# A change to a kernel

A Trainium2 kernel in raw Bass. Each change is traced through the code before it is run; then its result is given, and at the end why.

## The inputs

From the reference program:

~~~python
D_MODEL = 2048
BATCH = 1
SEQ = 256
DEPTH = 1
HEAD_DIM = 64
N_HEADS_SWA = 16
N_KV_SWA = 2
N_HEADS_FOX = 16
WINDOW = 128
BLOCK = 128
D_FF = 5632
CONV_WIDTH = 3
EPS = 1e-6
D_SWA = N_HEADS_SWA * HEAD_DIM
D_KV_SWA = N_KV_SWA * HEAD_DIM
D_FOX = N_HEADS_FOX * HEAD_DIM
D_MIX = D_SWA + D_FOX
D_IN = D_SWA + 2 * D_KV_SWA + 3 * D_FOX + N_HEADS_FOX
HEAD_DIM_2 = 128
DIL_PATTERNS = ((128, 1), (512, 4), (2048, 16))
A_HEADS_PER_GROUP = 4
A_HEADS = A_HEADS_PER_GROUP * len(DIL_PATTERNS)
A_OUT = A_HEADS_PER_GROUP * HEAD_DIM_2
B_HEADS = 8
B_WIDTH = B_HEADS * HEAD_DIM_2
MOBA_BLOCK = 256
MOBA_TOPK = 3
MOBA_CHUNK = 32
N_HEADS_TOTAL = A_HEADS + B_HEADS
N_BUCKETS = 32
MAX_DISTANCE = 2048
D_FF_2 = 4 * D_MODEL
SCALE = HEAD_DIM_2 ** -0.5
A_QKV = 3 * A_HEADS * HEAD_DIM_2
B_QKV = 3 * B_WIDTH
IN_WIDTH = A_QKV + B_QKV + 2 * D_MODEL
_drawn_inputs = setup_inputs
def setup_inputs(seed=0):
    out = dict(first_inputs(seed))
    for name, value in second_inputs(seed + 1).items():
        if name != "x":
            out[name + "_2"] = value
    return out
def setup_inputs(seed=0):
    import zlib
    import numpy as np
    out = dict(_drawn_inputs(seed))
    spreads = {}
    factors = {'conv_b': 3.313,
     'g_mix_2': 8.0,
     'q_norm_a_2': 8.0,
     'k_norm_a_2': 8.0,
     'q_norm_b_2': 8.0,
     'k_norm_b_2': 8.0,
     'g_mlp_2': 4.324}
    for name, (base, spread) in spreads.items():
        noise = np.random.default_rng([zlib.crc32(name.encode()), seed]).standard_normal(out[name].shape)
        drawn = base * np.exp(spread * noise) if base else spread * noise
        out[name] = __import__('jax').numpy.asarray(drawn.astype(out[name].dtype))
    for name, factor in factors.items():
        out[name] = (out[name] * factor).astype(out[name].dtype)
    return out
~~~

## The kernel

This version passes the check below. Parts that the changes do not touch are left out, as marked.

~~~python
from contextlib import ExitStack
import numpy as np
import concourse.bass as bass
from concourse import mybir
F32 = mybir.dt.float32
F32R = mybir.dt.float32r
ALU = mybir.AluOpType
ACT = mybir.ActivationFunctionType
AX = mybir.AxisListType
P = 128
T = 256
D = 2048
KT = D // P
EPS = 1e-6
BIG = 1e30
LOWEST = -3e38
HD1 = 64
# ... lines 18 to 23 left out
CHUNKS1 = (16, 16, 12)
HD2 = 128
A_HEADS = 12
A_SLOTS = 4
# ... lines 28 to 33 left out
N_DIST = 384
# ... lines 35 to 37 left out
AHEAD = 3
WIDE = 3
PV = {}
_at = 0
for _name, _n in (("pre_mix", KT), ("grp", KT), ("post_mix", KT), ("pre_ffn", KT), ("post_ffn", KT),
                  ("g_mix2", KT), ("g_mlp2", KT), ("qa", 1), ("ka", 1), ("qb", 1), ("kb", 1),
                  ("bf", 1), ("sinks", N_SWA), ("conv", 2 * F1T * 4)):
    PV[_name] = _at
    _at += _n
N_PV = _at
CS = {}
_at = 0
for _name, _n in (("ident", P), ("ones", P), ("triu", P), ("causal", T), ("window", T),
                  ("lhs_swa", T), ("rhs_swa", T), ("slope", 8), ("pick", 8), ("mA", 1), ("cA", 1),
                  ("mB", 1), ("cB", 1), ("sgn", 1)):
    CS[_name] = _at
    _at += _n
N_CS = _at
class Stage:
    def __init__(self, name, iters, units, blocks, mtiles, prev):
        self.name, self.iters, self.units, self.blocks, self.mtiles = name, iters, units, blocks, mtiles
# ... lines 59 to 64 left out
        self.prev = prev
        if prev:
            prev.next = self
# ... lines 68 to 74 stand in the diff
        return it * self.units + (self.ubase + k)
# ... lines 76 to 79 left out
    def splits(self, p):
        until = self.start[p] // self.blocks + AHEAD if p < self.nm - 1 else self.units - 1 + AHEAD
        before = self.start[p - 1] // self.blocks + AHEAD if p else AHEAD - 1
        return range(before + 1, until + 1)
# ... lines 84 to 100 left out
class Chain:
    def __init__(self, eng, sem, per, index):
        self.eng, self.sem, self.per, self.base, self.n = eng, sem, per, index * per, 0
    def __call__(self, ins):
        ins.then_inc(self.sem, 1)
        self.n += 1
        self.eng.wait_ge(self.sem, self.base + self.n)
    def end(self):
        assert self.n == self.per, (self.n, self.per)
def build(nc, dram, out):
    stages = make_stages()
    ST = {s.name: s for s in stages}
    pv_d, cs_d = dram["pv"], dram["cs"]
    xT_d = dram["xT"].rearrange("(k p) t -> p k t", p=P)
    out_d = out.rearrange("(k p) t -> p k t", p=P)
    bias_rows = nc.dram_tensor("bias_rows", [A_HEADS + B_HEADS, N_DIST], F32).ap()
    ctx = ExitStack()
    with ctx:
        def sb(name, shape, dt=F32):
            return ctx.enter_context(nc.sbuf_tensor(name, shape, dt))
        def sem(name):
            return ctx.enter_context(nc.semaphore(name))
# ... lines 123 to 127 left out
        hS = sb("hS", [P, KT, 2 * T], F32R)
        aS = sb("aS", [P, KT, 2 * T], F32R)
        pv = sb("pv", [P, N_PV])
        cs = sb("cs", [P, N_CS])
# ... lines 132 to 134 left out
        vT = sb("vT", [P, T])
        tmp = sb("tmp", [P, 2, T])
        bias5 = sb("bias5", [P, 5, T])
        sq = sb("sq", [P, 2 * T])
        sq2 = sb("sq2", [P, T])
        acc = sb("acc", [P, 2, T])
        rsb = sb("rsb", [P, 2, T])
        og = sb("og", [P, 2, T])
        ms = sb("ms", [P, 8])
        rs = sb("rs", [P, 8])
        ms5 = sb("ms5", [P, 5, 4])
        rs5 = sb("rs5", [P, 5, 4])
        nhalf = sb("nhalf", [P, 4])
# ... lines 148 to 159 left out
        q_swa, q_fox, k_fox, k_swa, r_swa, r_fox, l_fox, b_fox = (hb(i) for i in range(8))
        qk = [hb(2 * s, 2 * T) for s in range(5)]
        ub = [heads[:, i * 258:(i + 1) * 258] for i in range(4)]
        cv = [heads[:, 4 * 258 + i * T:4 * 258 + (i + 1) * T] for i in range(4)]
# ... lines 164 to 167 left out
        ones = cs[:, CS["ones"]:CS["ones"] + P]
# ... lines 169 to 171 left out
        def par(name, k=0, n=1):
            o = PV[name]
            if isinstance(k, int):
                return pv[:, o + k:o + k + n]
            return pv[:, bass.ds(k + o, n)]
        G = [ctx.enter_context(nc.psum_tensor(f"G{i}", [P, 512], F32)) for i in range(2)]
        SB = [ctx.enter_context(nc.psum_tensor(f"SB{i}", [P, 512], F32)) for i in range(5)]
        MB = ctx.enter_context(nc.psum_tensor("MB", [P, 512], F32))
        landed = [sem(f"landed{i}") for i in range(RAW_SLOTS)]
        hi_done, lo_done = sem("hi_done"), sem("lo_done")
# ... lines 182 to 187 stand in the diff
        bias_in = [sem(f"bias_in{i}") for i in range(5)]
# ... lines 189 to 191 left out
        h_ready = sem("h_ready")
        a_ready = sem("a_ready")
        a_hi = sem("a_hi")
        h_hi = sem("h_hi")
        og_done = sem("og_done")
        nfold = sem("norm_fold")
        nsq, nsum, nms, npow, nbc, ncopy = (sem(f"norm_{n}") for n in ("sq", "sum", "ms", "pow", "bc", "copy"))
# ... lines 199 to 201 left out
        smax_c, pre_c, z_c = sem("smax_c"), sem("pre_c"), sem("z_c")
        lf_mm, lf_copy, c_mm, c_done = sem("lf_mm"), sem("lf_copy"), sem("c_mm"), sem("c_done")
        S2, E2, R2, N2, T2, TC2, O2 = (sem(n) for n in ("S2", "E2", "R2", "N2", "T2", "TC2", "O2"))
        NM2, hn_sq, hn_mm, hn_v, hn_ms, hn_pow, hn_bc, hn_done = (
# ... lines 206 to 237 stand in the diff
            return SB[p] if is_wide(st, it) and p in (2, 3) else G[st.bank(p)]
        def wait_x(eng, n, j):
            if n == 0:
                eng.wait_ge(x_in[j], 16)
            elif j == 3:
# ... lines 243 to 274 stand in the diff
                    ("Q2", 8, 0), ("B1", 8, 0), ("S1", 9, 0), ("N2", 10, 0), ("Q3", 11, 0),
                    ("B2", 11, 0), ("S2", 12, 0), ("DA", 13, 0), ("N3", 13, 0), ("B3", 14, 0), ("Q4", 14, 0), ("TA", 14, 0),
                    ("S3", 0, 1), ("OA", 0, 1), ("D3", 1, 1), ("N4", 1, 1), ("B4", 2, 1), ("T3", 2, 1),
# ... lines 278 to 288 stand in the diff
            def body(it, first, last):
# ... lines 290 to 306 left out
                    step(name, n - 1)
# ... lines 308 to 318 stand in the diff
                    slot = (2 * (st.ubase + k) + half) % RAW_SLOTS
                    a, b = (0, st.half) if half == 0 else (st.half, st.blocks)
                    if not (isinstance(it, int) and 2 * st.u(it, k) + half < RAW_SLOTS):
                        sp.wait_ge(lo_done, h - (RAW_SLOTS - 1))
                    row = it * st.units + k
                    src = dram[st.name]
                    src = src[row] if isinstance(row, int) else src[bass.ds(row, 1)].rearrange("a p c -> (a p) c")
# ... lines 326 to 357 left out
            for m in range(KT):
                sp.wait_ge(x_done, m + 1)
                sp.dma_start(out_d[:, m, :], x[:, m, :]).then_inc(stored, 16)
# ... lines 361 to 367 stand in the diff
            A_BASE[f"up1_{c}"] = n_a
# ... lines 369 to 371 left out
        for c in range(F2T // KT):
# ... lines 373 to 379 stand in the diff
        @block.tensor
        def _(pe):
            def mm(o, w, m, start, stop):
                return pe.matmul(o, w, m, start=start, stop=stop, skip_group_check=False)
            def wide_start(st):
                for p in range(2):
                    if st.g(0, p) > 1:
# ... lines 387 to 393 stand in the diff
                        slot = (st.ubase + k) % W_SLOTS
# ... lines 395 to 403 left out
                        else:
                            one = mm(bank[:, T:], l_w, act[:, 0:T], False, False)
                            mm(bank[:, :], h_w, act, False, True).then_inc(mt_done, 1)
                            if p:
                                one.then_inc(unit_used, 1)
            def mtile(st, it, p, last):
# ... lines 410 to 425 stand in the diff
                    if within in (0, st.half):
                        pe.wait_ge(lo_done, 2 * st.u(it, k) + (1 if within == 0 else 2))
                    if p == 0 and st.name in FILL and FILL[st.name] is not None:
                        pe.wait_ge(h_ready, KT * FILL[st.name] + kk + 1)
# ... lines 430 to 438 left out
                    else:
                        one = mm(acc_bank[:, T:], l_w, act[:, 0:T], False, False)
                        end = mm(acc_bank[:, :], h_w, act, False, True)
# ... lines 442 to 454 stand in the diff
                for c in range(2):
                    end = mm(SB[1][:, c * P:(c + 1) * P], rs[:, c:c + 1].to_broadcast([P, P]), ident, True, True)
                end.then_inc(nbc, 1)
# ... lines 458 to 475 left out
            def step(name, it):
                if name == "P1":
                    pe.wait_ge(rows_in_sb, 1)
                    pe.wait_ge(ev_done, ST["pre"].g(0, 1) + 1)
                    for c in range(2):
# ... lines 481 to 487 stand in the diff
                    end.then_inc(lf_mm, 1)
                elif name == "P3":
# ... lines 490 to 550 left out
                elif name[0] == "O":
# ... lines 552 to 555 left out
                    for s in ss:
                        mm(MB[:, 0:T], vN[:, s, 0, :], probsT[s][:, 0:T], s == ss[0], False)
                        end = mm(MB[:, P:T], vN[:, s, 1, :], probsT[s][:, T:T + P], False, s == ss[-1])
                    end.then_inc(O2, 1)
# ... lines 560 to 566 stand in the diff
                       tab[0:N_BUCKETS + 4, A_HEADS + B_HEADS:], True, True).then_inc(rows_ps, 1)
                ST_NOW[0] = st.name
                run_stage(pe, st, step, mtile)
        @block.scalar
        def _(act):
            def split(st, it, k):
                slot = (st.ubase + k) % W_SLOTS
                u = st.u(it, k)
                if w0(u - W_SLOTS + 1) and not (isinstance(it, int) and u < W_SLOTS):
                    act.wait_ge(unit_used, u - W_SLOTS + 1)
                for half in range(2):
                    h0 = 2 * (st.ubase + k) + half
                    a, b = (0, st.half) if half == 0 else (st.half, st.blocks)
                    act.wait_ge(landed[h0 % RAW_SLOTS],
                                16 * (h0 // RAW_SLOTS + 1) + it * (16 * 2 * st.units // RAW_SLOTS))
                    act.activation(whi[:, slot, a * P:b * P], raw[:, h0 % RAW_SLOTS, 0:(b - a) * P],
                                   ACT.Copy).then_inc(hi_done, 1)
            def splits(st, it, p, last):
                for v in st.splits(p):
                    if v < st.units:
                        split(st, it, v)
                    elif not last:
                        split(st, it + 1, v - st.units)
                    elif st.next:
                        split(st.next, 0, v - st.units)
            def mtile(st, it, p, last):
# ... lines 593 to 601 stand in the diff
                    act.wait_ge(ev_done, g - 1)
                scale = HD1 ** -0.5 if st.name == "in1" and p < 2 else 1.0
                act.activation(tmp[:, st.bank(p), :], accumulator(st, it, p)[:, T:], ACT.Copy, scale=scale).then_inc(tmp_done, 1)
# ... lines 605 to 619 stand in the diff
# ... lines 620 to 630 left out
            def step(name, it):
                if name[0] == "Y":
# ... lines 633 to 641 left out
                    act.activation(sq2[:, :], tile_of(x if stage == "out2" else y, m), ACT.Square).then_inc(sqy, 1)
# ... lines 643 to 648 stand in the diff
                elif name == "V":
                    act.wait_ge(v_mm, it + 2)
                    act.activation(vN[:, 1, :, :].rearrange("p a b -> p (a b)"), SB[4][:, 0:T], ACT.Copy).then_inc(v_copy, 1)
# ... lines 652 to 663 left out
# ... lines 664 to 670 stand in the diff
                    act.activation(tile_of(aS, 8 * b + it)[:, 0:T], og[:, b, :], ACT.Copy).then_inc(a_hi, 1)
# ... lines 672 to 696 left out
                elif name[0] == "O":
                    b, ss = GROUP[name[1]]
# ... lines 699 to 733 stand in the diff
                    act.activation(bias5[0:A_HEADS + B_HEADS, :, :].rearrange("h a b -> h (a b)")[:, 0:N_DIST],
                                   SB[4][0:A_HEADS + B_HEADS, 0:N_DIST], ACT.Copy).then_inc(rows_in_sb, 1)
# ... lines 736 to 738 left out
        def _(dve):
            def split(st, it, k):
                slot = (st.ubase + k) % W_SLOTS
                for half in range(2):
                    h0 = 2 * (st.ubase + k) + half
                    a, b = (0, st.half) if half == 0 else (st.half, st.blocks)
                    dve.wait_ge(hi_done, 2 * st.u(it, k) + half + 1)
                    dve.tensor_tensor(wlo[:, slot, a * P:b * P], raw[:, h0 % RAW_SLOTS, 0:(b - a) * P],
                                      whi[:, slot, a * P:b * P].bitcast(F32), ALU.subtract).then_inc(lo_done, 1)
            def splits(st, it, p, last):
                for v in st.splits(p):
                    if v < st.units:
                        split(st, it, v)
                    elif not last:
                        split(st, it + 1, v - st.units)
                    elif st.next:
# ... lines 755 to 765 stand in the diff
            def read_out(st, it, p):
                g = st.g(it, p)
                A = accumulator(st, it, p)[:, 0:T]
                B = tmp[:, st.bank(p), :]
# ... lines 770 to 795 stand in the diff
# ... lines 796 to 800 left out
                    if p % 2:
# ... lines 802 to 808 stand in the diff
                    if c == 0:
                        add_to(tile_of(y, m))
                    else:
# ... lines 812 to 814 left out
# ... lines 815 to 824 stand in the diff
# ... lines 825 to 831 left out
                elif name == "out2" or name[:3] == "dn2":
# ... lines 833 to 835 left out
# ... lines 836 to 842 stand in the diff
                dve.memset(carrier[:, i:i + 1], 0.0)
            def logits(s, mask, bank):
# ... lines 845 to 847 left out
# ... lines 848 to 854 stand in the diff
                    dve.wait_ge(c_mm, 1)
                    dve.tensor_scalar(l_fox, SB[4][:, 0:T], cst("mA"), cst("cA"), ALU.mult, ALU.add)
                    dve.tensor_scalar(b_fox, SB[4][:, 0:T], cst("mB"), cst("cB"), ALU.mult, ALU.add).then_inc(c_done, 1)
# ... lines 858 to 911 left out
                elif name[0] == "F" and st[:3] == "up1":
                    p = int(name[1])
                    c0 = int(st[4])
                    first = 2 * sum(CHUNKS1[:c0])
                    i = first + it * 4 + p
                    c = Chain(dve, u_c, 3, i)
                    def w(k):
                        return par("conv", (it * 4 + (first + p)) * 4 + k)
# ... lines 920 to 926 stand in the diff
                    c.end()
# ... lines 928 to 934 stand in the diff
# ... lines 935 to 977 left out
                elif name[0] == "O":
                    b, ss = GROUP[name[1]]
                    q = 3 * it + b
                    dst = tile_of(aS, it if b == 0 else A_SLOTS + 2 * it + b - 1)
# ... lines 982 to 1021 stand in the diff
            dve.tensor_scalar(gqs[:, 1:2], par("qb"), HD2 ** -0.5, None, ALU.mult)
            dve.memset(acc[:, :, :], 0.0).then_inc(prep, 1)
            dve.wait_ge(prep, 1)
            n_memset = 1
# ... lines 1026 to 1038 stand in the diff
                    if st.name == "out1":
                        dve.wait_ge(ncopy, 3)
# ... lines 1041 to 1052 left out
        def _(pool):
            pool.memset(nhalf[:, :], -0.5).then_inc(r_half, 1)
# ... lines 1055 to 1060 stand in the diff
                    if name[0] == "N":
# ... lines 1062 to 1064 left out
                elif name[0] == "Y":
                    i = it * 4 + (int(name[1]) + KT * {"out1": 0, last1: 1, "out2": 2}[st])
                    pool.wait_ge(sqy, i + 1)
# ... lines 1068 to 1073 stand in the diff
                    j = sum(CHUNKS1[:c0]) + it * 2 + p // 2
                    dst = tile_of(aS, it * 2 + p // 2)
# ... lines 1076 to 1079 left out
                    pool.wait_ge(u_used, j + 1)
                    pool.tensor_copy(dst[:, 0:T], o).then_inc(u_done, 1)
                    pool.wait_ge(u_done, j + 1)
# ... lines 1083 to 1093 stand in the diff
def rel_bucket(d):
# ... lines 1095 to 1204 left out
def kernel(**inputs):
# ... lines 1206 to 1209 left out
    dram = {n: nc.dram_tensor(f"in_{n}", v.shape, F32, kind="ExternalInput").ap() for n, v in arrays.items()}
# ... lines 1211 to 1214 left out
~~~

## The check

Each version is built for the chip and then run in the instruction-level simulator with its race detector on. The run must end, and the outputs must be finite and agree with the reference within bounds. A version can fail by a data race, a semaphore race, a deadlock, NaN or inf, wrong values, a read of memory that it has not written, or a refusal by the build. The simulator fills memory that was never written with NaN and refuses most reads of bytes that still belong to an earlier tile.

## Change 1, to the kernel above

~~~diff
--- before.py
+++ after.py
@@ -68,7 +68,9 @@
         self.next = None
         self.bank0 = (prev.bank0 + prev.nm * (1 if prev.nm % 2 else 0)) % 2 if prev else 0
         self.half = (blocks + 1) // 2
-        self.wide = name in ("pre", "up1_0", "in2", "up2_0")
+        self.wide = name in ("up1_0", "in2", "up2_0")
+        self.scaled = {"pre": 3, "in1": 4, "in2": 15, "mix2": 2}.get(name, 4 if name[:3] == "up2" else 0)
+        self.sbase = prev.sbase + prev.iters * prev.scaled if prev else 0
     def g(self, it, p):
         return it * self.nm + (self.gbase + p)
     def u(self, it, k):
@@ -182,6 +184,7 @@
         unit_used = sem("unit_used")
         mt_done = sem("mt_done")
         tmp_done = sem("tmp_done")
+        summed = sem("summed")
         ev_done = sem("ev_done")
         const_in, masks_in = sem("const_in"), sem("masks_in")
         x_in = [sem(f"x_in{j}") for j in range(4)]
@@ -206,32 +209,34 @@
             sem(n) for n in ("NM2", "hn_sq", "hn_mm", "hn_v", "hn_ms", "hn_pow", "hn_bc", "hn_done"))
         A2c, B2c = sem("A2c"), sem("B2c")
         y_c, sqy, sqa, yg = sem("y_c"), sem("sqy"), sem("sqa"), sem("yg")
-        u_c, gelu_done, u_used, u_done = sem("u_c"), sem("gelu_done"), sem("u_used"), sem("u_done")
+        u_scaled, u_c, gelu_done, u_used, u_done = sem("u_scaled"), sem("u_c"), sem("gelu_done"), sem("u_used"), sem("u_done")
         r_done = sem("r_done")
         sig_in, sig_done, mix_c = sem("sig_in"), sem("sig_done"), sem("mix_c")
         mixed_done = sem("mixed_done")
         x_c, bx, bx_pool = sem("x_c"), sem("bx"), sem("bx_pool")
         x_done = sem("x_done")
         stored = sem("stored")
-        NORM_BEFORE = {"pre": (0,), "out1": (1, 2), "up1_0": (3, 4), "in2": (5, 6), "up2_0": (7,)}
+        NORM_BEFORE = {"out1": (1, 2), "up1_0": (3,), "in2": (5,)}
+        NORM_IN = {"pre": 0, "up1_0": 4, "in2": 6, "up2_0": 7}
+        GAIN = {0: "pre_mix", 1: "pre_ffn", 2: "g_mix2", 4: "g_mlp2"}
         FILL = {"pre": 0, "up1_0": 1, "in2": 2, "out2": 3, "up2_0": 4}
-        FILL_NORM = {0: 0, 1: 4, 2: 6, 4: 7}
-        OG_BASE = {0: 0, 1: 2 * KT, 2: 3 * KT, 4: 4 * KT}
         ACC_DONE = {0: (nfold, 5), 4: (nfold, 10), 6: (nfold, 15), 1: (o_acc, 16), 2: (o_acc, 16), 3: (sqa, KT), 5: (sqa, 2 * KT), 7: (sqa, 3 * KT)}
         AHI2 = 16 + A_SLOTS + B_HEADS
         GROUP = {"A": (0, (0, 1, 2)), "3": (1, (3,)), "4": (2, (4,))}
         ST_NOW = [None, None, None, None]
         r_half = sem("r_half")
-        scaled_tiles = [og[:, 0, :], og[:, 1, :], sq[:, 0:T], sq[:, T:]]
         def tile_of(tensor, i):
             if isinstance(i, int):
                 return tensor[:, i, :]
             return tensor[:, bass.ds(i, 1), :].rearrange("p a t -> p (a t)")
-        SPLIT_LATER = (f"dn1_{len(CHUNKS1) - 1}", "mix2", "out2")
+        SPLIT_LATER = (f"dn1_{len(CHUNKS1) - 1}", "mix2")
         def splits_when(st, it, p, last):
             if last and p == st.nm - 1 and st.name in SPLIT_LATER:
                 return "later"
             return "after" if is_wide(st, it) and p == WIDE - 1 and st.nm > WIDE else "before"
+        def input_of(st, p):
+            on_a = st.name == "out1" or st.name[:3] in ("dn1", "up2") or (st.name == "mix2" and p >= 2)
+            return aS if on_a else hS
         def is_wide(st, it):
             return st.wide and isinstance(it, int) and it == 0
         def accumulator(st, it, p):
@@ -243,32 +248,25 @@
                 eng.wait_ge(bx_pool, 2 * (n // 2 - 2) + 2)
             else:
                 eng.wait_ge(bx, 6 * (n // 2 - 2) + 2 * j + 2)
-        def residual(eng, sem_, per, n, groups):
-            eng.wait_ge(ncopy, n)
-            eng.wait_ge(yg, KT * (n // 2 - 1))
-            c = Chain(eng, sem_, per, n // 2 - 2)
-            for j in groups:
-                tiles = slice(4 * j, 4 * j + 4)
-                r = rsb[:, 0:1, :].to_broadcast([P, 4, T])
-                c(eng.tensor_tensor(y[:, tiles, :], y[:, tiles, :], r, ALU.mult))
-                c(eng.tensor_tensor(x[:, tiles, :], x[:, tiles, :], y[:, tiles, :], ALU.add))
-            c.end()
-        FOLD_ORDER = {0: (0, 1, 2, 3), 4: (0, 3, 1, 2), 6: (0, 3, 1, 2)}
+        def residual(eng, chain, n, j):
+            tiles = slice(4 * j, 4 * j + 4)
+            r = rsb[:, 0:1, :].to_broadcast([P, 4, T])
+            chain(eng.tensor_tensor(y[:, tiles, :], y[:, tiles, :], r, ALU.mult))
+            chain(eng.tensor_tensor(x[:, tiles, :], x[:, tiles, :], y[:, tiles, :], ALU.add))
         FOLD_BASE = {0: 0, 4: 5, 6: 10}
         def fold(eng, n, first, last):
             for i in range(first, last):
                 if i:
                     eng.wait_ge(nfold, FOLD_BASE[n] + i)
                 if i < 3:
-                    j = FOLD_ORDER[n][i + 1]
                     eng.wait_ge(nsq, 4 * (n // 2 - 1 if n else 0) + i + 2)
-                    dst, src = y[:, 0:4, :], y[:, 4 * j:4 * j + 4, :]
+                    dst, src = y[:, 0:4, :], y[:, 4 * i + 4:4 * i + 8, :]
                 else:
                     h = 2 if i == 3 else 1
                     dst, src = y[:, 0:h, :], y[:, h:2 * h, :]
                 eng.tensor_tensor(dst, dst, src, ALU.add).then_inc(nfold, 1)
         STEPS = {
-            "in1": [("P1", 0, 2), ("P2", 1, 2), ("P3", 2, 2),
+            "in1": [("P1", 1, 2), ("P2", 2, 2), ("P3", 3, 2),
                     ("R0", 0, 0), ("S1", 0, 1), ("T0", 0, 1), ("V", 1, 1), ("D1", 1, 1), ("O0", 1, 1),
                     ("S0", 2, 0), ("T1", 2, 1), ("D0", 3, 0), ("R1", 3, 0), ("O1", 3, 1)],
             "in2": [("Q0", 2, 0), ("N0", 4, 0), ("Q1", 5, 0), ("B0", 5, 0), ("S0", 6, 0), ("N1", 7, 0),
@@ -278,11 +276,12 @@
                     ("O3", 3, 1), ("S4", 3, 1), ("D4", 4, 1), ("T4", 5, 1), ("O4", 6, 1)],
         }
         for _n in [s.name for s in stages if s.name.startswith("up")]:
-            STEPS[_n] = [("F0", 1, 0), ("F1", 2, 0), ("G0", 2, 0), ("F2", 3, 0), ("M1", 3, 0),
-                         ("F3", 0, 1), ("G2", 0, 1), ("M3", 1, 1)] if _n[2] == "1" else [
-                             ("F0", 1, 0), ("F1", 2, 0), ("F2", 3, 0), ("F3", 0, 1)]
+            STEPS[_n] = [("X0", 1, 0), ("X1", 2, 0), ("F0", 2, 0), ("X2", 3, 0), ("F1", 3, 0), ("G0", 3, 0),
+                         ("X3", 0, 1), ("F2", 0, 1), ("M1", 0, 1), ("F3", 1, 1), ("G2", 1, 1), ("M3", 2, 1)
+                         ] if _n[2] == "1" else [("F0", 1, 0), ("F1", 2, 0), ("F2", 3, 0), ("F3", 0, 1)]
         STEPS["out1"] = [("Y0", 3, 0), ("Y1", 5, 0), ("Y2", 7, 0), ("Y3", 1, 1)]
-        STEPS[f"dn1_{len(CHUNKS1) - 1}"] = STEPS["out2"] = [("Y0", 2, 0), ("Y1", 3, 0), ("Y2", 0, 1), ("Y3", 1, 1)]
+        STEPS[f"dn1_{len(CHUNKS1) - 1}"] = [("Y0", 2, 0), ("Y1", 3, 0), ("Y2", 0, 1), ("Y3", 1, 1)]
+        STEPS["out2"] = [(a + s[1], p, w) for s, p, w in STEPS[f"dn1_{len(CHUNKS1) - 1}"] for a in "YH"]
         def run_stage(eng, st, step, mtile):
             steps = STEPS.get(st.name, [])
             wraps = any(w == 1 for _, _, w in steps)
@@ -308,11 +307,11 @@
         block = ctx.enter_context(nc.Block())
         @block.sync
         def _(sp):
+            sp.dma_start(pv[:, :], pv_d).then_inc(const_in, 16)
+            m0 = CS["causal"]
+            sp.dma_start(cs[:, 0:m0], cs_d[:, 0:m0]).then_inc(const_in, 16)
             for k in range(4):
                 sp.dma_start(x[:, 4 * k:4 * k + 4, :], xT_d[:, 4 * k:4 * k + 4, :]).then_inc(x_in[k], 16)
-            m0 = CS["causal"]
-            sp.dma_start(cs[:, 0:m0], cs_d[:, 0:m0]).then_inc(const_in, 16)
-            sp.dma_start(pv[:, :], pv_d).then_inc(const_in, 16)
             def load(st, it, k):
                 for half in range(2):
                     h = 2 * st.u(it, k) + half
@@ -361,7 +360,6 @@
             sp.wait_ge(stored, 16 * KT)
         EARLY_TILES = {2: range(0, 7), 3: range(7, 14)}
         LAST_TILES = range(14, KT)
-        FIRST_SPLITS = {0: 1, 3: 2}
         A_BASE = {"in1": 0}
         n_a = 2 * 8
         for c, n in enumerate(CHUNKS1):
@@ -373,7 +371,7 @@
             A_BASE[f"up2_{c}"] = n_a
             n_a += KT
         last1, last2 = f"dn1_{len(CHUNKS1) - 1}", f"dn2_{F2T // KT - 1}"
-        AFTER = {5: last1, 7: "out2"}
+        AFTER = {5: last1}
         NORMS = [("x", D), (0, N_SWA * HD1), (1, N_FOX * HD1), (0, D), ("x", D), (0, D), ("x", D), (0, D)]
         def w0(v):
             return not isinstance(v, int) or v > 0
@@ -387,7 +385,7 @@
                         pe.wait_ge(ev_done, st.g(0, p) - 1)
                 for kk in range(KT):
                     pe.wait_ge(h_ready, KT * FILL[st.name] + kk + 1)
-                    act = hS[:, kk, :]
+                    act = input_of(st, 0)[:, kk, :]
                     for p in range(WIDE):
                         flat = st.start[p] + kk
                         k, within = flat // st.blocks, flat % st.blocks
@@ -410,16 +408,20 @@
                 if is_wide(st, it) and p < WIDE:
                     if p == 0:
                         wide_start(st)
+                        norm_sums(NORM_IN[st.name])
                     return
                 g = st.g(it, p)
                 acc_bank = accumulator(st, it, p)
-                X = aS if st.name in ("out1",) or st.name[:2] == "dn" or (st.name == "mix2" and p >= 2) else hS
+                X = input_of(st, p)
                 first_block = {("out1", 1): 8, ("mix2", 3): A_SLOTS}.get((st.name, p % 2 if st.name == "out1" else p), 0)
                 f = g - st.free_after(p) + 1
                 if w0(f) and not (is_wide(st, it) and p == WIDE):
                     pe.wait_ge(ev_done, f)
                 n = st.mtiles[p]
+                spreads = st.name in NORM_IN and isinstance(it, int) and it == 0 and p == (WIDE if st.wide else 1)
                 for kk in range(n):
+                    if spreads and kk == 4:
+                        norm_spread(NORM_IN[st.name])
                     flat = st.start[p] + kk
                     k, within = flat // st.blocks, flat % st.blocks
                     slot = (st.ubase + k) % W_SLOTS
@@ -442,13 +444,16 @@
                         end.then_inc(mt_done, 1)
                     if kk == 0 and p == WIDE if is_wide(st, it) and k < W_SLOTS else within == 0 and (st.prev or k):
                         one.then_inc(unit_used, 1)
-            def norm(n):
+                if st.name in NORM_IN and not st.wide and p == 0:
+                    norm_sums(NORM_IN[st.name])
+            def norm_sums(n):
                 src, _ = NORMS[n]
                 pe.wait_ge(*ACC_DONE[n])
                 for c in range(2):
                     total = y[:, 0, c * P:(c + 1) * P] if src == "x" else acc[:, src, c * P:(c + 1) * P]
-                    end = mm(SB[2 * c][:, 0:1], total, ones[:, 0:1], True, True)
+                    end = mm(SB[4 * c][:, 0:1], total, ones[:, 0:1], True, True)
                 end.then_inc(nsum, 1)
+            def norm_spread(n):
                 pe.wait_ge(npow, n + 1)
                 if n:
                     pe.wait_ge(ncopy, n)
@@ -481,7 +486,7 @@
                         end = pe.transpose(SB[4][:, c * P:(c + 1) * P], vT[:, c * P:(c + 1) * P], ident)
                     end.then_inc(v_mm, 1)
                 elif name == "P2":
-                    pe.wait_ge(z_c, 5)
+                    pe.wait_ge(z_c, 6)
                     pe.wait_ge(v_copy, 1)
                     for c in range(2):
                         end = pe.transpose(SB[4][:, c * P:(c + 1) * P], sq[:, T + c * P:T + (c + 1) * P], ident)
@@ -560,7 +565,8 @@
             pe.wait_ge(const_in, 32)
             for st in stages:
                 for n in NORM_BEFORE.get(st.name, ()):
-                    norm(n)
+                    norm_sums(n)
+                    norm_spread(n)
                 if st.name == "in1":
                     pe.wait_ge(masks_in, 32)
                     mm(SB[4][0:A_HEADS + B_HEADS, 0:N_DIST], tab[0:N_BUCKETS + 4, 0:A_HEADS + B_HEADS],
@@ -593,9 +599,11 @@
                 when = splits_when(st, it, p, last)
                 if when == "before":
                     splits(st, it, p, last)
+                if st.name in NORM_IN and isinstance(it, int) and it == 0 and p == 1:
+                    spread(NORM_IN[st.name])
                 if st.name == "mix2" and last and p in EARLY_TILES:
                     act.wait_ge(mt_done, st.g(it, 1) + 1)
-                    fill(FILL["out2"], EARLY_TILES[p])
+                    fill_mixed(EARLY_TILES[p])
                 g = st.g(it, p)
                 act.wait_ge(mt_done, g + 1)
                 if w0(g - 1):
@@ -605,15 +613,15 @@
                 if when == "after":
                     splits(st, it, p, last)
                 if st.name == "pre" and p == 2:
-                    act.wait_ge(z_c, 1)
+                    act.wait_ge(z_c, 2)
                     act.activation(sq2[:, :], sq2[:, :], ACT.Exp).then_inc(z_c, 1)
-                    act.wait_ge(z_c, 2)
+                    act.wait_ge(z_c, 3)
                     act.activation(sq2[:, :], sq2[:, :], ACT.Ln, bias=1.0).then_inc(z_c, 1)
                 if st.name[:3] == "up2":
                     c = int(st.name[4])
                     i = KT * c + it * 4 + p
                     act.wait_ge(r_done, i + 1)
-                    act.activation(tile_of(aS, it * 4 + p)[:, 0:T], cv[p], ACT.Copy).then_inc(a_hi, 1)
+                    act.activation(tile_of(hS, it * 4 + p)[:, 0:T], cv[p], ACT.Copy).then_inc(a_hi, 1)
                 if st.name == "mix2" and p < 2:
                     act.wait_ge(ev_done, g + 1)
                     act.activation(og[:, p, :], og[:, p, :], ACT.Sigmoid).then_inc(sig_done, 1)
@@ -643,6 +651,10 @@
                     if stage != "out2":
                         act.activation(tile_of(y, m), tile_of(y, m), ACT.Copy,
                                        scale=par("post_mix" if stage == "out1" else "post_ffn", m)).then_inc(yg, 1)
+                elif name[0] == "H":
+                    m = it * 4 + int(name[1])
+                    act.wait_ge(x_c, m + 1)
+                    act.activation(tile_of(aS, m)[:, 0:T], tile_of(x, m), ACT.Copy, scale=par("g_mlp2", m)).then_inc(h_hi, 1)
                 elif name == "P1":
                     act.wait_ge(v_mm, 1)
                     act.activation(vN[:, 0, :, :].rearrange("p a b -> p (a b)"), SB[4][:, 0:T], ACT.Copy).then_inc(v_copy, 1)
@@ -664,7 +676,7 @@
                 elif ST_NOW[1] == "in1" and name[0] == "O":
                     b = int(name[1])
                     q = 2 * it + b
-                    act.wait_ge(og_done, KT + q + 1)
+                    act.wait_ge(og_done, q + 1)
                     if w0(q):
                         act.wait_ge(o_acc, q)
                     act.activation(sq2[:, :], MB[:, 0:T], ACT.Square).then_inc(o_sq, 1)
@@ -699,35 +711,38 @@
                     act.wait_ge(O2, 3 * it + b + 1)
                     act.activation(tile_of(aS, it if b == 0 else A_SLOTS + 2 * it + b - 1)[:, 0:T], MB[:, 0:T],
                                    ACT.Copy).then_inc(a_hi, 1)
+            def spread(n):
+                src, _ = NORMS[n]
+                act.wait_ge(nbc, n + 1)
+                act.activation(rsb[:, src if n in (1, 2) else 0, :], SB[1][:, 0:T], ACT.Copy).then_inc(ncopy, 1)
             def norm(n):
-                src, _ = NORMS[n]
-                if src == "x":
-                    for j in FOLD_ORDER[n]:
-                        wait_x(act, n, j)
-                        act.activation(y[:, 4 * j:4 * j + 4, :], x[:, 4 * j:4 * j + 4, :], ACT.Square).then_inc(nsq, 1)
-                if n == 0:
-                    split(stages[0], 0, 0)
                 if n in AFTER:
                     splits(ST[AFTER[n]], ST[AFTER[n]].iters - 1, ST[AFTER[n]].nm - 1, True)
-                act.wait_ge(nbc, n + 1)
-                act.activation(rsb[:, src if n in (1, 2) else 0, :], SB[1][:, 0:T], ACT.Copy).then_inc(ncopy, 1)
-            def fill(f, tiles=range(KT)):
+                spread(n)
+            def fill_x(f, n):
+                for j in range(4):
+                    wait_x(act, n, j)
+                    if f == 0 and j == 0:
+                        act.wait_ge(const_in, 32)
+                    if f == 0 and j == 3:
+                        split(stages[0], 0, 0)
+                    for t in range(4 * j, 4 * j + 4):
+                        act.activation(hS[:, t, 0:T], x[:, t, :], ACT.Copy, scale=par(GAIN[f], t)).then_inc(h_hi, 1)
+                    act.activation(y[:, 4 * j:4 * j + 4, :], x[:, 4 * j:4 * j + 4, :], ACT.Square).then_inc(nsq, 1)
+            def fill_mixed(tiles):
                 for t in tiles:
-                    if f == 0 and t in FIRST_SPLITS:
-                        split(stages[0], 0, FIRST_SPLITS[t])
-                    if f == 3:
-                        act.wait_ge(mixed_done, t + 1)
-                        src = y[:, t, :]
-                    else:
-                        act.wait_ge(og_done, OG_BASE[f] + t + 1)
-                        src = scaled_tiles[t % 4]
-                    act.activation(hS[:, t, 0:T], src, ACT.Copy).then_inc(h_hi, 1)
+                    act.wait_ge(mixed_done, t + 1)
+                    act.activation(hS[:, t, 0:T], y[:, t, :], ACT.Copy).then_inc(h_hi, 1)
             for st in stages:
                 for n in NORM_BEFORE.get(st.name, ()):
                     norm(n)
-                if FILL.get(st.name) is not None:
-                    fill(FILL[st.name], LAST_TILES if st.name == "out2" else range(KT))
+                if st.name in ("pre", "up1_0", "in2"):
+                    fill_x(FILL[st.name], NORM_IN[st.name])
+                if st.name == "pre":
+                    for k in range(1, AHEAD):
+                        split(st, 0, k)
                 if st.name == "out2":
+                    fill_mixed(LAST_TILES)
                     splits(ST["mix2"], KT - 1, 3, True)
                 if st.name == "in1":
                     act.wait_ge(rows_ps, 1)
@@ -755,11 +770,15 @@
                         split(st.next, 0, v - st.units)
             def mtile(st, it, p, last):
                 when = splits_when(st, it, p, last)
-                if when == "before":
+                first = st.name in NORM_IN and isinstance(it, int) and it == 0
+                if when == "before" and not (first and (p == 1 or p == 0 and st.name == "in2")):
                     splits(st, it, p, last)
+                if first and p == 0:
+                    norm(NORM_IN[st.name])
+                    splits(st, it, 1, last)
                 if st.name == "mix2" and last and p in EARLY_TILES:
                     dve.wait_ge(mt_done, st.g(it, 1) + 1)
-                    fill(FILL["out2"], EARLY_TILES[p])
+                    fill_mixed(EARLY_TILES[p])
                 read_out(st, it, p)
                 if when == "after":
                     splits(st, it, p, last)
@@ -770,26 +789,37 @@
                 dve.wait_ge(tmp_done, g + 1)
                 def add_to(dest):
                     dve.tensor_tensor(dest, A, B, ALU.add).then_inc(ev_done, 1)
+                def times_rms(dest):
+                    if st.name in NORM_IN and isinstance(it, int) and it == 0 and p == 0:
+                        dve.wait_ge(ncopy, NORM_IN[st.name] + 1)
+                    dve.wait_ge(summed, it * st.scaled + (st.sbase + p + 1))
+                    dve.tensor_tensor(dest, dest, rsb[:, 0, :], ALU.mult).then_inc(ev_done, 1)
+                def scaled_to(dest):
+                    dve.tensor_tensor(dest, A, B, ALU.add).then_inc(summed, 1)
+                    times_rms(dest)
                 def self_wait():
                     dve.wait_ge(ev_done, g + 1)
                 name = st.name
                 if name == "pre":
                     if p < 2:
-                        add_to((k_swa, vT[:, :])[p])
+                        scaled_to((k_swa, vT[:, :])[p])
                     else:
                         z, lf = sq[:, 0:T], sq[:, T:2 * T]
-                        dve.scalar_tensor_tensor(z, A, par("bf"), B, ALU.add, ALU.add).then_inc(ev_done, 1)
+                        scaled_to(z)
                         self_wait()
+                        dve.tensor_scalar(z, z, par("bf"), None, ALU.add).then_inc(z_c, 1)
+                        dve.wait_ge(z_c, 1)
                         dve.scalar_tensor_tensor(sq2[:, :], z, -1.0, z, ALU.mult, ALU.min).then_inc(z_c, 1)
-                        dve.wait_ge(z_c, 3)
+                        dve.wait_ge(z_c, 4)
                         dve.scalar_tensor_tensor(lf, z, 0.0, sq2[:, :], ALU.min, ALU.subtract).then_inc(z_c, 1)
-                        dve.wait_ge(z_c, 4)
+                        dve.wait_ge(z_c, 5)
                         dve.tensor_scalar(lf, lf, cst("sgn"), None, ALU.mult).then_inc(z_c, 1)
                 elif name == "in1":
                     if p < 2:
-                        dve.scalar_tensor_tensor((q_swa, q_fox)[p], A, HD1 ** -0.5, B, ALU.mult, ALU.add).then_inc(ev_done, 1)
+                        dve.scalar_tensor_tensor((q_swa, q_fox)[p], A, HD1 ** -0.5, B, ALU.mult, ALU.add).then_inc(summed, 1)
+                        times_rms((q_swa, q_fox)[p])
                     else:
-                        add_to((k_fox, vT[:, :])[p - 2])
+                        scaled_to((k_fox, vT[:, :])[p - 2])
                 elif name == "out1":
                     half = og[:, p % 2, :]
                     add_to(half)
@@ -802,7 +832,10 @@
                         c(dve.tensor_tensor(tile_of(y, m), og[:, 0, :], og[:, 1, :], ALU.add))
                         c.end()
                 elif name[:3] == "up1":
-                    add_to(ub[p][:, 2:2 + T])
+                    i = 2 * sum(CHUNKS1[:int(name[4])]) + it * 4 + p
+                    if w0(i - 1):
+                        dve.wait_ge(u_scaled, i - 1)
+                    add_to(sq[:, p % 2 * T:(p % 2 + 1) * T])
                 elif name[:3] == "dn1":
                     c = int(name[4])
                     m = it * 4 + p
@@ -815,10 +848,10 @@
                         dve.tensor_tensor(tile_of(y, m), tile_of(y, m), og[:, p % 2, :], ALU.add).then_inc(y_c, 1)
                 elif name == "in2":
                     s, part = divmod(p, 3)
-                    add_to((qk[s][:, 0:T], qk[s][:, T:2 * T], vT[:, :])[part])
+                    scaled_to((qk[s][:, 0:T], qk[s][:, T:2 * T], vT[:, :])[part])
                 elif name == "mix2":
                     if p < 2:
-                        add_to(og[:, p, :])
+                        scaled_to(og[:, p, :])
                     else:
                         br = sq[:, (p - 2) * T:(p - 1) * T]
                         add_to(br)
@@ -836,7 +869,7 @@
                     dve.tensor_tensor(tile_of(x, m), tile_of(x, m), og[:, p % 2, :], ALU.add).then_inc(
                         x_done if name == last2 else x_c, 1)
                 elif name[:3] == "up2":
-                    add_to(ub[p][:, 0:T])
+                    scaled_to(ub[p][:, 0:T])
                     self_wait()
                     dve.scalar_tensor_tensor(cv[p], ub[p][:, 0:T], 0.0, ub[p][:, 0:T], ALU.max, ALU.mult).then_inc(r_done, 1)
             def carry_waits(i):
@@ -848,7 +881,10 @@
                 return end
             def step(name, it):
                 st = ST_NOW[2]
-                if name == "P2":
+                if name[0] == "H":
+                    m = it * 4 + int(name[1])
+                    low_part(tile_of(aS, m), m, 4)
+                elif name == "P2":
                     dve.wait_ge(lf_mm, 1)
                     dve.tensor_copy(og[:, 0, :], SB[4][:, 0:T]).then_inc(lf_copy, 1)
                 elif name == "P3":
@@ -920,7 +956,7 @@
                     n_used = sum(CHUNKS1[:c0]) + it * 2 + p // 2 - 1
                     if w0(n_used):
                         dve.wait_ge(u_used, n_used)
-                    dve.wait_ge(ev_done, ST[st].g(it, p) + 1)
+                    dve.wait_ge(u_scaled, i + 1)
                     c(dve.tensor_scalar(cv[p], ub[p][:, 0:T], w(0), w(3), ALU.mult, ALU.add))
                     c(dve.scalar_tensor_tensor(cv[p], ub[p][:, 1:1 + T], w(1), cv[p], ALU.mult, ALU.add))
                     c(dve.scalar_tensor_tensor(cv[p], ub[p][:, 2:2 + T], w(2), cv[p], ALU.mult, ALU.add))
@@ -928,7 +964,7 @@
                 elif name[0] == "F":
                     p = int(name[1])
                     i = KT * int(st[4]) + it * 4 + p
-                    dst = tile_of(aS, it * 4 + p)
+                    dst = tile_of(hS, it * 4 + p)
                     dve.wait_ge(a_hi, AHI2 + i + 1)
                     dve.tensor_tensor(dst[:, T:], cv[p], dst[:, 0:T].bitcast(F32), ALU.subtract).then_inc(a_ready, 1)
                 elif name[0] == "N":
@@ -982,40 +1018,31 @@
                     dve.wait_ge(a_hi, KT + q + 1)
                     dve.tensor_tensor(dst[:, T:], MB[:, 0:T], dst[:, 0:T].bitcast(F32), ALU.subtract).then_inc(a_ready, 1)
             def norm(n):
-                src, width = NORMS[n]
-                if n in (4, 6):
-                    residual(dve, bx, 6, n, range(3))
-                if src == "x":
-                    fold(dve, n, 1 if n else 0, 5)
+                _, width = NORMS[n]
                 dve.wait_ge(nsum, n + 1)
                 for c in range(2):
-                    end = dve.tensor_scalar(ms[:, c:c + 1], SB[2 * c][:, 0:1], 1.0 / width, EPS, ALU.mult, ALU.add)
+                    end = dve.tensor_scalar(ms[:, c:c + 1], SB[4 * c][:, 0:1], 1.0 / width, EPS, ALU.mult, ALU.add)
                 end.then_inc(nms, 1)
                 if n in AFTER:
                     splits(ST[AFTER[n]], ST[AFTER[n]].iters - 1, ST[AFTER[n]].nm - 1, True)
-            def fill(f, tiles=range(KT)):
-                gain = {0: "pre_mix", 1: "pre_ffn", 2: "g_mix2", 4: "g_mlp2"}.get(f)
-                if gain:
-                    dve.wait_ge(ncopy, FILL_NORM[f] + 1)
-                def scaled(t):
-                    if t > 3:
-                        dve.wait_ge(h_hi, KT * f + t - 3)
-                        dve.wait_ge(h_ready, KT * f + t - 3)
-                    dve.scalar_tensor_tensor(scaled_tiles[t % 4], x[:, t, :], par(gain, t), rsb[:, 0, :], ALU.mult,
-                                             ALU.mult).then_inc(og_done, 1)
-                if gain:
-                    scaled(0)
-                    scaled(1)
+            def low_part(dst, t, f):
+                dve.wait_ge(h_hi, t + (KT * f + 1))
+                dve.scalar_tensor_tensor(dst[:, T:], tile_of(x, t), par(GAIN[f], t), dst[:, 0:T].bitcast(F32),
+                                         ALU.mult, ALU.subtract).then_inc(h_ready, 1)
+            def fill_x(f, n):
+                if n:
+                    dve.wait_ge(ncopy, n)
+                    dve.wait_ge(yg, KT * (n // 2 - 1))
+                    c = Chain(dve, bx, 6, n // 2 - 2)
+                for j in range(4):
+                    if n and j < 3:
+                        residual(dve, c, n, j)
+                    for t in range(4 * j, 4 * j + 4):
+                        low_part(hS[:, t, :], t, f)
+            def fill_mixed(tiles):
                 for t in tiles:
-                    if f == 0 and t in FIRST_SPLITS:
-                        split(stages[0], 0, FIRST_SPLITS[t])
-                    if gain and t + 2 < KT:
-                        scaled(t + 2)
-                    dve.wait_ge(h_hi, KT * f + t + 1)
-                    if gain:
-                        dve.wait_ge(og_done, OG_BASE[f] + t + 1)
-                    src = scaled_tiles[t % 4] if gain else y[:, t, :]
-                    dve.tensor_tensor(hS[:, t, T:], src, hS[:, t, 0:T].bitcast(F32), ALU.subtract).then_inc(h_ready, 1)
+                    dve.wait_ge(h_hi, KT * FILL["out2"] + t + 1)
+                    dve.tensor_tensor(hS[:, t, T:], y[:, t, :], hS[:, t, 0:T].bitcast(F32), ALU.subtract).then_inc(h_ready, 1)
             dve.wait_ge(const_in, 32)
             dve.tensor_scalar(nsink[:, :], par("sinks", 0, N_SWA), -1.0, None, ALU.mult)
             dve.tensor_scalar(gqs[:, 0:1], par("qa"), HD2 ** -0.5, None, ALU.mult)
@@ -1026,13 +1053,21 @@
             for st in stages:
                 for n in NORM_BEFORE.get(st.name, ()):
                     norm(n)
-                if st.name == "pre":
-                    split(st, 0, 0)
                 if st.name == "in1":
                     dve.wait_ge(masks_in, 32)
-                if FILL.get(st.name) is not None:
-                    fill(FILL[st.name], LAST_TILES if st.name == "out2" else range(KT))
+                if st.name in ("pre", "up1_0", "in2"):
+                    n = NORM_IN[st.name]
+                    fill_x(FILL[st.name], n)
+                    if st.name == "pre":
+                        split(st, 0, 0)
+                    if st.name == "in2":
+                        splits(st, 0, 0, False)
+                    fold(dve, n, 2, 5)
+                    if st.name == "pre":
+                        for k in range(1, AHEAD):
+                            split(st, 0, k)
                 if st.name == "out2":
+                    fill_mixed(LAST_TILES)
                     splits(ST["mix2"], KT - 1, 3, True)
                 if st.name in ("out1", last1, "out2"):
                     dve.wait_ge(nsum, {"out1": 3, last1: 4, "out2": 6}[st.name])
@@ -1055,6 +1090,9 @@
             pool.wait_ge(r_half, 1)
             def mtile(st, it, p, last):
                 pass
+            def power(n):
+                pool.wait_ge(nms, n + 1)
+                pool.tensor_tensor(rs[:, 0:2], ms[:, 0:2], nhalf[:, 0:2], ALU.pow).then_inc(npow, 1)
             def step(name, it):
                 st = ST_NOW[3]
                 if st == "in2":
@@ -1068,6 +1106,17 @@
                     if w0(i):
                         pool.wait_ge(sqa, i)
                     pool.tensor_tensor(acc[:, 0, :], acc[:, 0, :], sq2[:, :], ALU.add).then_inc(sqa, 1)
+                elif name[0] == "X":
+                    p = int(name[1])
+                    first = 2 * sum(CHUNKS1[:int(st[4])])
+                    i = first + it * 4 + p
+                    if isinstance(i, int) and i == 0:
+                        pool.wait_ge(ncopy, NORM_IN["up1_0"] + 1)
+                    pool.wait_ge(ev_done, ST[st].g(it, p) + 1)
+                    if w0(i - 3):
+                        pool.wait_ge(u_c, 3 * (i - 3))
+                    pool.tensor_tensor(ub[p][:, 2:2 + T], sq[:, p % 2 * T:(p % 2 + 1) * T], rsb[:, 0, :],
+                                       ALU.mult).then_inc(u_scaled, 1)
                 elif name[0] == "M":
                     p = int(name[1])
                     c0 = int(st[4])
@@ -1083,11 +1132,16 @@
                     pool.tensor_tensor(dst[:, T:], o, dst[:, 0:T].bitcast(F32), ALU.subtract).then_inc(a_ready, 1)
             for st in stages:
                 for n in NORM_BEFORE.get(st.name, ()):
+                    power(n)
+                if st.name in NORM_IN:
+                    n = NORM_IN[st.name]
                     if n in (4, 6):
-                        residual(pool, bx_pool, 2, n, (3,))
-                        fold(pool, n, 0, 1)
-                    pool.wait_ge(nms, n + 1)
-                    pool.tensor_tensor(rs[:, 0:2], ms[:, 0:2], nhalf[:, 0:2], ALU.pow).then_inc(npow, 1)
+                        pool.wait_ge(ncopy, n)
+                        pool.wait_ge(yg, KT * (n // 2 - 1))
+                        residual(pool, Chain(pool, bx_pool, 2, n // 2 - 2), n, 3)
+                    if n != 7:
+                        fold(pool, n, 0, 2)
+                    power(n)
                 ST_NOW[3] = st.name
                 if st.name in ("out1", last1, "in2", "out2") or st.name[:3] == "up1":
                     run_stage(pool, st, step, mtile)
~~~

### Trace

1. The diff, hunk by hunk.
 - Stage: `pre` stops being wide; `scaled` and `sbase` number the new semaphore `summed`.
 - Names: `u_scaled` added; `NORM_IN` puts norms 0, 4, 6, 7 inside `pre`, `up1_0`, `in2`, `up2_0`; `scaled_tiles`, `OG_BASE`, `FOLD_ORDER` go; `out2` leaves `SPLIT_LATER`; `input_of` chooses hS or aS.
 - Helpers and steps: `residual` takes a chain, `fold` goes in tile order, `X` steps join up1, `H` steps join out2, P1 to P3 move one mtile later.
 - Sync: `pv` and `cs` load before x.
 - PE: `norm` splits into `norm_sums` (SB[0], SB[4]) and `norm_spread` (SB[1]), the latter at `kk == 4` of mtile WIDE or 1.
 - ACT: `spread` (rsb, `ncopy`) runs at p == 1 of a NORM_IN stage; `fill_x` copies x times gain unscaled; up2 results go to hS.
 - DVE: `scaled_to` and `times_rms` multiply by rsb after the matmul; `norm` moves into mtile p == 0.
 - Pool: `power`, two folds, `X` from sq to ub.

2. Folding counts. For n = 0 pool's i = 0 waits nsq 2 and i = 1 waits nfold 1 and nsq 3; DVE's i = 2 waits nfold 2 and nsq 4, and i = 3, 4 follow. Five increments per norm fit `FOLD_BASE` 0, 5, 10 and `ACC_DONE` 5, 10, 15. For n = 4 the nsq base is 4, for n = 6 it is 8, and ACT adds four each time. This agrees.

3. Fill counts. h_hi takes 16 per fill in order 0, 1, 2, 3 (mixed), 4 (H). `low_part` for H waits `t + (KT * f + 1)` = 65 for t = 0, after 64 earlier increments. The H writes into aS follow `x_c`, which follows out2's evacuation, so mix2's PE reads of aS are over: TensorE matmuls complete in program order, as the Trainium skill's TensorE page states. No fault here.

4. `pre`, traced with one unit per mtile (the unit table is left out). PE runs mtile 0, then `norm_sums(0)` on nfold 5, which pool and DVE reach before DVE's mtiles. PE enters mtile 1, and at kk = 4 waits npow 1. DVE at p = 0 does splits(0), then `norm(0)` giving nms 1; pool gives npow 1. ACT at p = 0 only waits mt_done 1 and writes tmp; at p = 1 it does splits(1), then `spread(0)` on nbc 1. DVE's `times_rms` for p = 0 waits ncopy 1. Nothing on ACT before p = 1 needs DVE's scaled result for p = 0: the z_c block is at p == 2. The chain runs.

5. `up1_0`. `wide_start`, `norm_sums(4)`, then mtile 3 with the spread. ACT's p = 0 part asks only mt_done and earlier ev_done. DVE's up1 read_out writes sq with no ncopy wait; pool's X0 waits ncopy 5. The sq slot for index 2 waits `u_scaled` ≥ 1, so slot 0 was read; a middle index 6 waits 5; the last of a 44-pair run, 87, waits 86. `ub[p]` reuse at index 4 waits `u_c` ≥ 3, which is F0 of index 0. Each reuse is guarded.

6. `in2`. Does a step placed at mtile 2 (`"Q0", 2, 0`) wait for scaled q or k before mtile 3 issues the spread? The body of the Q steps is left out, so nothing is concluded from it. DVE's p = 0 skips the early splits and then norm(6); ACT's p = 0 has no wait on read_out of the same mtile in printed lines.

7. `up2_0`, ACT side, p = 0, it = 0. The mtile body in order is: splits; `if st.name in NORM_IN and isinstance(it, int) and it == 0 and p == 1: spread(NORM_IN[st.name])`, false at p = 0; `act.wait_ge(mt_done, g + 1)`; the tmp activation; then
 `if st.name[:3] == "up2":` with c = 0, i = 0, `act.wait_ge(r_done, i + 1)`, that is r_done ≥ 1. So ACT's stream stops there until DVE reports index 0.

8. Who raises r_done to 1? DVE's read_out, up2 branch: `scaled_to(ub[p][:, 0:T])`, `self_wait()`, then the `scalar_tensor_tensor` with `.then_inc(r_done, 1)`. `scaled_to` calls `times_rms`, which at p == 0 of it 0 does `dve.wait_ge(ncopy, NORM_IN[st.name] + 1)`. NORM_IN["up2_0"] is 7, so ncopy ≥ 8.

9. Who raises ncopy to 8? Printed increments come only from `spread`, one per norm. Norms 0 to 6 have given 7 by the end of in2 (0; 1, 2; 3; 4; 5; 6). The eighth is `spread(7)`, which ACT reaches at p == 1 of up2_0. NORM_BEFORE no longer lists up2_0, so ACT does not do it ahead of the stage, and `fill_x` is not called for it.

10. The cycle: ACT at p = 0 waits r_done 1; r_done needs DVE's `times_rms`; that needs ncopy 8; that is behind ACT's own wait. The Trainium skill's PSUM page says the ScalarE queue is strict FIFO, so `spread` cannot overtake the wait. Could another value satisfy r_done? It is a semaphore of up2 read_outs, and up2_0 is the first of those stages; nothing earlier printed increments it.

11. Does PE or pool open the loop? PE goes on: wide_start, `norm_sums(7)` on sqa 48, mtile 3, spread at kk = 4, nbc 8 after npow 8 from pool. These may all complete, yet ACT never consumes nbc. Before the change norm 7 ran ahead of the stage on ACT, so its r_done wait met a ready DVE.

12. Could it = 0 be a register value there, so that the ncopy wait is not emitted? `is_wide` needs an int 0 for the stage's wide path, and the same test gates `spread` and `norm`; the new code presumes a peeled first trip, as the old wide code did.

13. Weighing. The pre, up1 and H paths close on their counts; the Q0 order in in2 stays undecided and would end in a stall too. The up2_0 cycle needs no timing and stands on every schedule: the run should reach up2_0 and then stop with ACT on r_done and DVE on ncopy. A deadlock is forecast.

Verdict before the run: it deadlocks (chance of passing: 3 in 100).

### Result

The version deadlocked.

~~~text
DeadlockException: Deadlock detected!
simulate(): machine quiescent with 9 timeline(s) still parked — deadlock:
  Core 0: ACT waits for DVE, DVE waits for ACT.
  The program has branches, so an instruction said to be still to come may never run.
  Core 0: ACT is stuck at I-15161 (Activation, kernel.py:624): r_done (Sem185) is 0 and must be >= 1. DVE I-20307 (TensorScalarPtr, kernel.py:874) would add 1, but comes 5 instructions after I-20298, where DVE is stuck; 47 more instructions would add to it.
  Core 0: DVE is stuck at I-20298 (TensorTensor, kernel.py:761): hi_done (Sem104) is 670 and must be >= 671. ACT I-15164 (Activation, kernel.py:588) would add 1, but comes 2 instructions after I-15161, where ACT is stuck; 151 more instructions would add to it.
  Core 0: PE is stuck at I-23018 (FusedRegOps, just before kernel.py:381): ev_done (Sem110) is 343 and must be >= 346. DVE I-20305 (TensorTensor, kernel.py:796) would add 1, but comes 4 instructions after I-20298, where DVE is stuck; 79 more instructions would add to it.
  Core 0: PL is stuck at I-22723 (EventSemaphore, just after kernel.py:1095): barrier_Pool_Activation_PE_DVE_SP_gather (Sem96) is 0 and must be >= 4. SP I-22720 (Drain, just after kernel.py:359) would add 1, but comes 226 instructions after I-22852, where SP is stuc
~~~

## Trying a fix

Steps 7 to 10 found it: ACT is stuck on `r_done` 0, needing 1. DVE stops earlier than forecast, at line 761 on `hi_done` 670 of 671, in `splits(st, it, 1, last)`. ACT must issue both those splits and `spread` before its `r_done` wait.

~~~diff
--- before.py
+++ after.py
@@ -598,7 +598,8 @@
             def mtile(st, it, p, last):
                 when = splits_when(st, it, p, last)
-                if when == "before":
+                early = st.name == "up2_0" and isinstance(it, int) and it == 0
+                if when == "before" and not (early and p == 1):
                     splits(st, it, p, last)
-                if st.name in NORM_IN and isinstance(it, int) and it == 0 and p == 1:
+                if st.name in NORM_IN and isinstance(it, int) and it == 0 and p == 1 and not early:
                     spread(NORM_IN[st.name])
                 if st.name == "mix2" and last and p in EARLY_TILES:
@@ -618,4 +619,7 @@
                     act.wait_ge(z_c, 3)
                     act.activation(sq2[:, :], sq2[:, :], ACT.Ln, bias=1.0).then_inc(z_c, 1)
+                if early and p == 0:
+                    splits(st, it, 1, last)
+                    spread(NORM_IN[st.name])
                 if st.name[:3] == "up2":
                     c = int(st.name[4])
~~~

ACT now issues its index 0 `tmp`, the splits of p == 1 and `spread(7)` before waiting for `r_done`, the order that already worked in `up1_0`. PE's wait for `ev_done` 346 likely lies in the next trip, so `nbc` 8 needs nothing from ACT's blocked part. Split counts and order are kept. The remaining risk is a race or wrong value in the hS path of up2 and dn2, not yet run. Chance of passing: 85 in 100.

The patched version passed the check.

The run confirms that the cycle is gone and that no second fault shows in the simulator; it was not run on a chip. The patch cures it and keeps change 1 whole. It gives up the early copy of index 0 into hS, now behind the p == 1 splits and `spread`. Placing PE's `ev_done` wait in the next trip rests on left-out lines.

## Why change 1 failed

The rule comes from the code and the message: ACT's program order puts its wait on `r_done` before the work that lets DVE raise it. Before the change norm 7 ran ahead of the stage, and DVE's `mtile` did the p == 1 splits only after the read-out of p == 0.

A chip should hang too (not run): the waits are the program's own, and the Trainium skill's PSUM page calls the ScalarE queue strict FIFO.

The trace in hindsight. The forecast was right. Step 7 decided it, with ACT stopped on `r_done` ≥ 1. The other half of the cycle is a real edge, but not the one met first.

Step 13: "DVE on ncopy" is false; DVE stands on `hi_done`. Step 10, "needs ncopy 8", names a later edge. Step 4 lists "splits(0), then `norm(0)`" and leaves out the `splits(st, it, 1, last)` that follows, the line that stops DVE in `up2_0`. The "only" in steps 4 and 5 is too strong: ACT at p == 0 also runs `splits`, whose waits are on `landed` and `unit_used`; this does not change the forecast.

The numbers of steps 2, 3, 5 and 9 recount correctly. Step 11's pool claim is settled: Pool reached the closing barrier. Step 4 assumed one unit per mtile, and step 6 rested on left-out lines. Step 13's "would end in a stall too" is false for `in2`: the failing run had already passed it on its way to `up2_0`, and the patched version passes with its steps unchanged.

To carry over. When one engine's work for the next tile is pulled ahead of its read-out, check that the engine feeding it does not first wait, in its own program order, for that read-out's result; follow every wait up to the read-out, not only the new semaphore.
